# A change to a kernel

A Trainium2 kernel in raw Bass. Each change is traced through the code before it is run; then its result is given, and at the end why.

## The inputs

From the reference program:

~~~python
D_MODEL = 1024
BATCH = 1
SEQ = 256
DEPTH = 4
MEM_LEN = 256
N_MIXERS = 3
MIX_W = 3 * D_MODEL // 4
XATTN_HEADS = 4
XATTN_W = D_MODEL - MIX_W
XATTN_HD = XATTN_W // XATTN_HEADS
DA_HD = 64
DA_HEADS = MIX_W // (2 * DA_HD)
Q_BLOCK = 128
N_BUCKETS = 32
MAX_DISTANCE = 128
HG_DK = 128
HG_HEADS = MIX_W // HG_DK
HG_DV = MIX_W // HG_HEADS
HG_CHUNK = 64
CONV_W = 3
D_FF = ((8 * D_MODEL // 3 + 255) // 256) * 256
LN_EPS = 1e-5
ALPHA = (2 * DEPTH) ** 0.25
BETA = (8 * DEPTH) ** -0.25
N_ATTN = (DEPTH + 2) // 3
N_HGRN = (DEPTH + 1) // 3
N_CONV = DEPTH // 3
ATTN_IN = 3 * MIX_W + XATTN_W
HGRN_IN = 5 * MIX_W + XATTN_W
CONV_IN = 3 * MIX_W + XATTN_W
kernel_name = 'hybrid_diffattn_hgrn2_shortconv_encoder'
_drawn_inputs = setup_inputs
def setup_inputs(seed: int = 0) -> dict:
    key = jax.random.key(seed)
    ks = jax.random.split(key, 18)
    def nrm(k, shape, scale):
        return jax.random.normal(k, shape, jnp.float32) * scale
    return {
        'x': nrm(ks[0], (BATCH, SEQ, D_MODEL), 1.0),
        'mem': nrm(ks[1], (BATCH, MEM_LEN, D_MODEL), 1.0),
        'rel_bias': nrm(ks[2], (N_BUCKETS, DA_HEADS), 0.5),
        'attn_w_in': nrm(ks[3], (N_ATTN, D_MODEL, ATTN_IN), D_MODEL ** -0.5),
        'attn_lambda': nrm(ks[4], (N_ATTN, 4, DA_HD), 0.1),
        'attn_subln': 1.0 + nrm(ks[5], (N_ATTN, 2 * DA_HD), 0.02),
        'hgrn_w_in': nrm(ks[6], (N_HGRN, D_MODEL, HGRN_IN), D_MODEL ** -0.5),
        'hgrn_lower_bound': 1.0 + nrm(ks[7], (DEPTH, 2, MIX_W), 0.1),
        'hgrn_norm': 1.0 + nrm(ks[8], (N_HGRN, MIX_W), 0.02),
        'conv_w_in': nrm(ks[9], (N_CONV, D_MODEL, CONV_IN), D_MODEL ** -0.5),
        'conv_w': nrm(ks[10], (N_CONV, CONV_W, MIX_W), CONV_W ** -0.5),
        'mem_w_kv': nrm(ks[11], (DEPTH, D_MODEL, 2 * XATTN_W), D_MODEL ** -0.5),
        'w_o': nrm(ks[12], (DEPTH, D_MODEL, D_MODEL), BETA * D_MODEL ** -0.5),
        'ln_gain': 1.0 + nrm(ks[13], (DEPTH, 2, D_MODEL), 0.02),
        'ln_bias': nrm(ks[14], (DEPTH, 2, D_MODEL), 0.02),
        'ffn_w_up': nrm(ks[15], (DEPTH, D_MODEL, 2 * D_FF), D_MODEL ** -0.5),
        'ffn_conv': nrm(ks[16], (DEPTH, CONV_W, 2 * D_FF), CONV_W ** -0.5),
        'ffn_w_down': nrm(ks[17], (DEPTH, D_FF, D_MODEL), BETA * D_FF ** -0.5),
    }
def setup_inputs(seed=0):
    import zlib
    import numpy as np
    out = dict(_drawn_inputs(seed))
    spreads = {}
    factors = {'attn_subln': 8.0, 'hgrn_lower_bound': 8.0, 'hgrn_norm': 25.421}
    for name, (base, spread) in spreads.items():
        noise = np.random.default_rng([zlib.crc32(name.encode()), seed]).standard_normal(out[name].shape)
        drawn = base * np.exp(spread * noise) if base else spread * noise
        out[name] = __import__('jax').numpy.asarray(drawn.astype(out[name].dtype))
    for name, factor in factors.items():
        out[name] = (out[name] * factor).astype(out[name].dtype)
    return out
~~~

## The kernel

This version passes the check below. Parts that the changes do not touch are left out, as marked.

~~~python
import math
from contextlib import ExitStack
import numpy as np
import concourse.bass as bass
from concourse import mybir
P = 128
SEQ = 256
D = 1024
KT = D // P
TT = SEQ // P
DEPTH = 4
MIX = 768
HEADS = MIX // P
PAIRS = HEADS // 2
XH = 4
XHD = 64
XW = XH * XHD
HD = 64
NB = 32
MAXD = 128
DFF = 2816
GROUPS = DFF // (2 * P)
UPT = 2 * DFF // P
EPS = 1e-5
ALPHA = (2 * DEPTH) ** 0.25
UNIT = 8 * P
WARM_UP = 2
WARM_NORM = 6
RAW, SPLIT, AHEAD = 5, 5, 4
LEVELS = 8
ALU = mybir.AluOpType
ACT = mybir.ActivationFunctionType
# ... lines 33 to 35 left out
AX = mybir.AxisListType.X
def layer_kind(layer):
    return ("attn", "hgrn", "conv")[layer % 3]
def make_schedule():
    chunks, items = [], []
    rounded = set()
    def round_early(u):
        rounded.add(u)
        items.append(("hi", u))
    def split_units(u):
        items.extend([("lo", u)] if u in rounded else [("hi", u), ("lo", u)])
    late = []
    LATER = {"UA": "taps", "UB": "taps"}
    def chunk(form, role, layer, index, between=(), after=(), held=False, late_unit=False):
# ... lines 50 to 75 left out
    for layer in range(DEPTH):
        kind = layer_kind(layer)
        it = lambda name, *a: (name, layer, *a)
# ... lines 79 to 83 left out
        if kind == "attn":
            order = [("F", "QK", h) for h in range(HEADS)] + [("T", "V", 0), ("T2", "V", 1), ("T2", "V", 2)]
            at = {0: [it("xlog", 0), it("xlog", 1)], 1: [it("xexp", 0)],
                  2: [it("xexp", 1), it("xprob", 0), it("xswap", 0), it("xfetch", 0)],
                  3: [it("xprob", 1), it("xswap", 1), it("xfetch", 1)],
                  5: [it("log", 0), it("log", 1)], 6: [it("exp", 0)], 7: [it("exp", 1)],
                  8: [it("prob", 0), it("swap", 0)],
                  9: [it("prob", 1), it("swap", 1), it("fetch", 0), it("fetch", 1), it("log", 2), it("log", 3)],
                  10: [it("exp", 2)], 11: [it("exp", 3), it("prob", 2), it("swap", 2), it("fetch", 2), it("xpv", 0), it("xpv", 1)],
                  12: [it("prob", 3), it("swap", 3), it("fetch", 3), it("spread", 0)],
                  13: [it("spread", 1), it("log", 4), it("log", 5)],
                  14: [it("pv", 0), it("pv", 1), it("ms", 0), it("exp", 4)],
                  15: [it("tok", 0), ("seed", 2 * layer, 1), it("exp", 5), it("prob", 4)],
                  16: [it("spread", 2)], 17: [it("scale", 0), it("prob", 5), it("spread", 3)],
                  18: [it("pv", 2), it("pv", 3), it("turnw", 4)], 19: [it("turnw", 5), it("ms", 1), it("tok", 1)],
                  20: [it("pv", 4), it("pv", 5), it("scale", 1)], 21: [it("ms", 2), it("tok", 2)], 22: [it("scale", 2)]}
            at[14].append(("seed", 2 * layer, 0))
            if layer == 0:
                order[1:1] = [("F", "KM", 0), ("T", "VM", 0)]
                at = {h + 4: row for h, row in at.items()}
                at[5].append(("prepare",))
# ... lines 105 to 182 left out
def trunk_kernel(nc, stream, x, x_t, mem_t, rel_bias, ln, lam, subln, lower, hnorm, cconv, fconv,
# ... lines 184 to 192 left out
    role_ord, seen = {}, {}
    for c, (form, role, layer, index) in enumerate(chunks):
        role_ord[c] = seen.get(role, 0)
        seen[role] = role_ord[c] + 1
    sig_ord = {c: n for n, c in enumerate(c for c, ch in enumerate(chunks) if ch[1] in ("FF", "FB", "HQ", "HG"))}
    value_ord = {}
    for c, (form, role, layer, index) in enumerate(chunks):
# ... lines 200 to 202 left out
    ordinal, seen = {}, {}
    for pos, item in enumerate(items):
        ordinal[pos] = seen.get(item[0], 0)
        seen[item[0]] = ordinal[pos] + 1
# ... lines 207 to 213 left out
    logit_name = [i[0] for i in items if i[0] in ("xlog", "log")]
    head_logit = [n for n, name in enumerate(logit_name) if name == "log"]
    exp_ord = {pos: n for n, pos in enumerate(p for p, i in enumerate(items) if i[0] in ("xexp", "exp"))}
    logits_of = {item[1]: logit_ord[pos] + 1 for pos, item in enumerate(items) if pos in logit_ord}
    prob_pos = [pos for pos, i in enumerate(items) if i[0] in ("xprob", "prob")]
    prob_ord = {(items[pos][0][:-4],) + items[pos][1:]: n for n, pos in enumerate(prob_pos)}
    swap_count, swap_ord, turned_ord, seen = {}, {}, {}, {}
    for item in items:
        if item[0] in ("xswap", "swap"):
            n = prob_ord[("x" if item[0][0] == "x" else "",) + item[1:]]
            swap_count[n] = seen[n % 2] = seen.get(n % 2, 0) + 1
            swap_ord[n] = len(swap_ord) + 1
        elif item[0] == "turnw":
            n = prob_ord["", item[1], item[2]]
            turned_ord[n] = len(turned_ord) + 1
    def weights_of(item):
        return prob_ord[("x" if item[0][0] == "x" else "",) + item[1:]]
    EARLY_TURNS = {(m, 1) for m in range(2 * DEPTH - 1)}
    turn_ord = {}
    for item in items:
        if item[0] == "turn":
# ... lines 235 to 240 left out
    for pos, item in enumerate(items):
# ... lines 242 to 247 left out
            banks = ()
        elif name in ("turn", "xturn"):
            banks = (0, 1)
        elif (name == "early" and item[2] == 0 or name == "half" and item[2] == 0 and item[1] not in early) and (
                chunks[item[1]][1] in ("UA", "UB") or item[1] in xq_wide | qk_wide):
            banks = (proj_ord[item[1]] % 2,)
        elif name in ("turnw", "bias_rows"):
            banks = (0,)
        elif name == "scale" and layer_kind(item[1]) == "attn":
            banks = (item[2] % 2,)
        elif name == "pv" and item[2] == 4:
            banks = (0,)
        elif name == "hpv" and item[2] + 1 < PAIRS:
# ... lines 261 to 265 left out
        elif name in ("scale", "hpv") or (name == "pv" and item[2] % 2 == 0):
# ... lines 267 to 278 left out
    with ExitStack() as ctx:
        def sb(name, shape, dt=F32):
            return ctx.enter_context(nc.sbuf_tensor(name, shape, dt))
        def sem(name):
            return ctx.enter_context(nc.semaphore(name))
        PAIR = [ctx.enter_context(nc.psum_tensor(f"pair{b}", [P, 2, 512], F32)) for b in range(2)]
        PROJ, SIDE = [t[:, 0, :] for t in PAIR], [t[:, 1, :] for t in PAIR]
        ACC_PAIR = [ctx.enter_context(nc.psum_tensor(f"acc{b}", [P, 2, 512], F32)) for b in range(2)]
        ACC = [t[:, i, :] for t in ACC_PAIR for i in range(2)]
# ... lines 288 to 304 left out
        with ExitStack() as place:
            def here(name, shape, dt=F32):
                return place.enter_context(nc.sbuf_tensor(name, shape, dt))
            prob = here("prob", [P, 2, 2, 2, SEQ])
            xprobT = here("xprobT", [P, 4 * SEQ])
        with ExitStack() as place:
            gate = here("gate", [P, PAIRS, 512])
            OD = here("od", [P, PAIRS, 2, 2, P])
# ... lines 313 to 339 left out
        QD, KE, TOT = [[t[:, d] for d in range(2)] for t in (qd, ke, tot)]
        q0 = sb("q0", [P, HEADS, SEQ])
        ksum = sb("ksum", [P, HEADS, SEQ])
        DG = sb("dg", [P, PAIRS, 2, 2, P])
# ... lines 344 to 346 left out
        ident = sb("ident", [P, P])
# ... lines 348 to 373 left out
        def level_keys(p):
            return ex[:].rearrange("p a b c s -> p (a b c s)")[:, p * 512:(p + 1) * 512]
        def crossed(of, lower, start, count, b):
            other = HEADS * SEQ
            return bass.AP(tensor=of, offset=lower * other + start,
                           ap=[[2 * other, P], [2 * b, count // (2 * b)], [b + (1 - 2 * lower) * other, 2], [1, b]])
        def block_parts(of, p, b, upper, count):
            other = HEADS * SEQ
            return bass.AP(tensor=of, offset=2 * p * SEQ + upper * b,
                           ap=[[2 * other, P], [other + (1 - 2 * upper) * b, 2], [2 * b, SEQ // b],
                               [1 if count else 0, b]])
        def head_out(layer, p):
            return QD[0][:, 2 * p:2 * p + 2, :].rearrange("p h s -> p (h s)") if layer == 1 else a_out[:, p, :]
        def head_sq(layer, p):
            return QD[1][:, 2 * p:2 * p + 2, :].rearrange("p h s -> p (h s)") if layer == 1 else a_sq[:, p, :]
        raw_landed = [sem(f"raw_landed{i}") for i in range(RAW)]
        hi_ready, lo_ready, unit_done = sem("hi_ready"), sem("lo_ready"), sem("unit_done")
        first_hi, first_lo = sem("first_hi"), sem("first_lo")
        acc_done, seeded = sem("acc_done"), sem("seeded")
        x_landed = sem("x_landed")
        xT_landed = [sem(f"xT_landed{q}") for q in range(4)]
        first_landed = [sem(f"first_landed{u}") for u in range(4)]
        cut_hi, cut_lo = [{"x": sem(f"x_{name}"), "mem": sem(f"mem_{name}")} for name in ("hi", "lo")]
        mem_landed, ident_landed = [sem("mem_landed0"), sem("mem_landed1")], sem("ident_landed")
# ... lines 398 to 402 left out
        rows_done, rows_ready = sem("rows_done"), sem("rows_ready")
        xq_lower, qk_lower = sem("xq_lower"), sem("qk_lower")
        xq_ready, km_ready, vm_ready = sem("xq_ready"), sem("km_ready"), sem("vm_ready")
        qk_ready, v_ready, value_done = sem("qk_ready"), sem("v_ready"), sem("value_done")
        logits_done, max_ready, exp_ready = sem("logits_done"), sem("max_ready"), sem("exp_ready")
        xprob_ready, xprob_turned, xprobT_ready, swapped = sem("xprob_ready"), sem("xprob_turned"), sem("xprobT_ready"), sem("swapped")
        prob_ready, prob_turned, probT_ready = sem("prob_ready"), sem("prob_turned"), sem("probT_ready")
        head_landed = sem("head_landed")
        swap_stored = [sem(f"swap_stored{s}") for s in range(2)]
        swap_landed = [sem(f"swap_landed{s}") for s in range(2)]
        pv_done, xpv_done, sq_ready = sem("pv_done"), sem("xpv_done"), sem("sq_ready")
        ms_eps_ready, ms_r_ready, tok_ready = sem("ms_eps_ready"), sem("ms_r_ready"), sem("tok_ready")
        scale_done, scale_hi, scale_read, mix_ready, xmix_ready = sem("scale_done"), sem("scale_hi"), sem("scale_read"), sem("mix_ready"), sem("xmix_ready")
# ... lines 416 to 425 left out
        scratch = nc.dram_tensor("bias_scratch", [HEADS, 512], F32, kind="Internal").ap()
        swap_scratch = [nc.dram_tensor(f"swap_scratch{n}", [4, 4, 32, 256 if items[pos][0] == "xprob" else 128], F32, kind="Internal").ap()
# ... lines 428 to 434 left out
        SMALL = 16 * (len(small) - 4 + 1)
        def first_of(layer, roles):
            return next(c for c, ch in enumerate(chunks) if ch[2] == layer and ch[1] in roles)
        load_gains = {}
        for layer in range(DEPTH):
            load_gains[first_of(layer, ("XQ",)) + 8] = 2 * layer
            load_gains[first_of(layer, ("UA",)) + 8] = 2 * layer + 1
        def act_of(form, role, layer, index):
            if role in ("KM", "VM"):
                return [lambda k, s: memT_hi[:, k, s], lambda k, s: memT_lo[:, k, s]]
            if role == "WO":
                return [lambda k, s: mixT_hi[:, 2 * index[1] + k, s], lambda k, s: mixT_lo[:, 2 * index[1] + k, s]]
            if role == "DN":
                g = index[1] % 2
                return [lambda k, s: gT_hi[:, g, k, s], lambda k, s: gT_lo[:, g, k, s]]
            return [lambda k, s: xT_hi[:, k, s], lambda k, s: xT_lo[:, k, s]]
        def norms_before(layer, role):
            return 2 * layer + (1 if role in ("UA", "UB") else 0)
        def proj_read(n):
            c = proj_chunk[n]
            form, role, layer, index = chunks[c]
            u = role_ord[c]
            return {"XQ": lambda: (xq_ready, u + 1), "KM": lambda: (km_ready, u + 1), "VM": lambda: (vm_ready, u + 1),
                    "QK": lambda: (qk_ready, u + 1), "V": lambda: (v_ready, value_ord[layer, index] + 1),
                    "HV": lambda: (v_ready, value_ord[layer, index] + 1),
                    "UA": lambda: (hid_ready, 2 * u + 1), "UB": lambda: (hid_ready, 2 * u + 2),
                    "FF": lambda: (sig_ready, sig_ord[c] + 1), "FB": lambda: (sig_ready, sig_ord[c] + 1),
                    "HQ": lambda: (sig_used, sig_ord[c] + 1), "HG": lambda: (sig_used, sig_ord[c] + 1),
                    "CG": lambda: (prod_ready, u + 1), "CB": lambda: (gb_read, u + 1)}[role]()
        def values_of(layer, p):
            return value_ord[layer, 0 if p == 0 else 2] + 1
        def logits_read(n):
            return (exp_ready if logit_name[n] == "xlog" else max_ready), n + 1
        def side_read(b, n):
# ... lines 469 to 477 left out
            if name == "scale":
                return (mix_ready, PAIRS * item[1] + item[2] + 1) if layer_kind(item[1]) == "attn" else (scale_read, item[2] + 1)
            if name == "level":
                return (off_ready, item[2] + 1) if item[3] == LEVELS else (level_read[item[2]], item[3] + 1)
            if name in ("pv", "hpv"):
                return sq_ready, pair_ord[item[1], item[2] if name == "hpv" else item[2] // 2] + 1
            if name == "turnw":
                return probT_ready, turned_ord[prob_ord["", item[1], item[2]]]
            return {"bias_rows": rows_ready, "xpv": xmix_ready}[name], u + 1
        def scale_hi_count(layer, p):
            return sum(1 for i in items if i[0] == "scale" and layer_kind(i[1]) == "attn" and i[1:] <= (layer, p))
        def x_count(m, t, h):
            return 2 * (TT * m + t) + h + 1
        def ex_free(n):
            if n in swap_count:
                return swap_stored[n % 2], 64 * swap_count[n]
            return xprob_ready, items[prob_pos[n]][2] + 1
        def swap_source(n):
            s = n % 2
            return (ex[:, s] if items[prob_pos[n]][0] == "xprob" else prob[:, s, 1:2]).rearrange("p i t s -> p (i t s)")
        def swap_target(n):
            name, layer, h = items[prob_pos[n]]
            if name == "prob":
                place = a_sq[:, 1 + h % 2]
            elif h:
                place = xprobT[:]
            elif layer_kind(layer) == "attn":
                place = probT[:, 4:6].rearrange("p h t k s -> p (h t k s)")
            else:
                place = prob[:, 0].rearrange("p i t s -> p (i t s)")
            return place.rearrange("p (a e) -> p a e", a=4)
        def side_bank(pos, k=0):
            return SIDE[side_ord[pos, k][0]]
        def turn_bank(pos, b):
            return ACC[b] if items[pos][1:3] in EARLY_TURNS else side_bank(pos, b)
        def quarter(of, q):
            at = q % 2 * 512
            return of[:, q // 2, at:at + 512].rearrange("p (k s) -> p k s", k=2)
        def turn_parts(item):
            return range(2) if len(item) == 3 else item[3:]
        block = ctx.enter_context(nc.Block())
        @block.sync
        def _(sp):
            def load_unit(u):
                sp.dma_start(raw[:, u % RAW, :], stream[u // 2, :, (u % 2) * UNIT:(u % 2 + 1) * UNIT]).then_inc(
                    raw_landed[u % RAW], 16)
# ... lines 524 to 534 left out
            def load_bias():
                sp.dma_start(bias[:], bass.AP(tensor=scratch.tensor, offset=1,
                                              ap=[[1, P], [512, HEADS], [1, 384]])).then_inc(bias_landed, 16)
            def next_unit(u):
# ... lines 539 to 562 left out
                if u == RAW + 6:
                    sp.wait_ge(rows_ready, 1)
                    sp.dma_start(scratch, bias_rows[:]).then_inc(rows_out, 16)
                if u == RAW + 8:
                    sp.wait_ge(rows_out, 16)
# ... lines 568 to 571 left out
            for item in items:
# ... lines 573 to 577 left out
                elif name in ("xswap", "swap"):
                    n = weights_of(item)
                    sp.wait_ge(swapped, swap_ord[n])
                    for a in range(4):
                        rows = slice(32 * a, 32 * a + 32)
                        sp.dma_start(swap_scratch[n][a].rearrange("b i e -> i b e"), swap_source(n)[rows].rearrange(
                            "i (b e) -> i b e", b=4)).then_inc(swap_stored[n % 2], 16)
                elif name in ("xfetch", "fetch"):
                    n = weights_of(item)
                    if swap_count[n] > 1:
                        sp.wait_ge(swap_landed[n % 2], 16 * (swap_count[n] - 1))
                    if name == "fetch" and item[2] >= 2:
                        sp.wait_ge(head_landed, 4 * (item[1] // 3) + item[2] - 1)
                    if name == "xfetch" and item[2] and item[1]:
                        sp.wait_ge(xpv_done, 2 * item[1])
                    sp.wait_ge(swap_stored[n % 2], 64 * swap_count[n])
                    sp.dma_start(swap_target(n), swap_scratch[n].rearrange("a b i e -> (b i) a e")).then_inc(swap_landed[n % 2], 16)
            for t in range(TT):
                for h in range(2):
                    at = slice(h * 512, (h + 1) * 512)
                    sp.wait_ge(x_ready, x_count(2 * DEPTH - 1, t, h))
                    sp.dma_start(out_dram[:, t, at], x_tok[:, t, at]).then_inc(out_landed, 16)
            sp.wait_ge(out_landed, 16 * 2 * TT)
        @block.tensor
        def _(pe):
            def side(pos, k=0):
                b, n = side_ord[pos, k]
                if n:
                    pe.wait_ge(*side_read(b, n - 1))
                return SIDE[b]
            def logits_banks(pos):
                n = logit_ord[pos]
                if n >= 2:
                    pe.wait_ge(*logits_read(n - 2))
                return ACC[2 * (n % 2)], ACC[2 * (n % 2) + 1]
            HI, LO = [(w_hi, xT_hi), (w_hi, xT_lo)], [(w_lo, xT_hi)]
# ... lines 614 to 752 left out
                    def add(c, ks, t, h):
                        b_hi, b_lo = act_of(*chunks[c])
                        n, tok, dst, at = chunks[c][3][0], slice(t * P, (t + 1) * P), ACC[2 * t + h][:], slice(h * 512, h * 512 + 512)
                        for k in ks:
                            slot = (2 * c + k) % SPLIT
                            end = n == chunks_of_sum - 1 and k == 1
                            pe.matmul(dst, b_hi(k, tok), w_hi[:, slot, at], start=False, stop=False, skip_group_check=True)
                            pe.matmul(dst, b_hi(k, tok), w_lo[:, slot, at], start=False, stop=False, skip_group_check=True)
                            last = pe.matmul(dst, b_lo(k, tok), w_hi[:, slot, at], start=False, stop=end, skip_group_check=True)
                        return last
# ... lines 763 to 783 left out
            def idle_work(count):
                for _ in range(count):
                    pe.matmul(ACC[0][:], zeros[:, 0:P], zeros[:], start=True, stop=True)
# ... lines 787 to 789 left out
            for pos, item in enumerate(items):
# ... lines 791 to 843 left out
                elif name == "xturn":
                    n = prob_ord["x", item[1], item[2]]
                    pe.wait_ge(xprob_ready, ordinal[pos] + 1)
                    for i in range(2):
                        bank = side(pos, i)
                        for k in range(2):
                            for t in range(TT):
                                last = pe.transpose(bank[:, k * SEQ + t * P:k * SEQ + (t + 1) * P],
                                                    prob[:, n % 2, i, t, k * P:(k + 1) * P], ident[:])
                        last.then_inc(xprob_turned, 1)
                elif name == "turnw":
                    layer, h = item[1:]
                    n = prob_ord["", layer, h]
                    if ordinal[pos] == 0:
                        pe.wait_ge(ident_landed, 16)
                    pe.wait_ge(prob_ready, ordinal[pos] + 1)
                    bank = side(pos)
                    for k in range(2):
                        for t in range(TT):
                            last = pe.transpose(bank[:, k * SEQ + t * P:k * SEQ + (t + 1) * P],
                                                prob[:, n % 2, 0, t, k * P:(k + 1) * P], ident[:])
                    last.then_inc(prob_turned, 1)
                elif name == "xpv":
                    layer, pr = item[1:]
                    u = ordinal[pos]
                    n = weights_of(item)
                    if n in swap_count:
                        pe.wait_ge(swap_landed[n % 2], 16 * swap_count[n])
                        weights = swap_target(n).rearrange("p a (i t k j) -> p i k t a j", i=2, t=2, k=2)
                    else:
# ... lines 874 to 877 left out
                    for k in range(2):
                        for i in range(2):
                            last = pe.matmul(bank[64 * i:64 * i + 64, 0:SEQ].rearrange("p (t a j) -> p t a j", t=2, a=4),
                                             vm[:, k, (2 * pr + i) * XHD:(2 * pr + i + 1) * XHD],
                                             weights[:, i, k], start=(k == 0), stop=(k == 1))
                    last.then_inc(xpv_done, 1)
                elif name == "pv":
                    layer, h = item[1:]
                    n = weights_of(item)
                    if n in turned_ord:
                        pe.wait_ge(probT_ready, turned_ord[n])
                    else:
                        pe.wait_ge(head_landed, 4 * (layer // 3) + h + 1)
                    pe.wait_ge(v_ready, values_of(layer, h // 2))
                    bank = side(pos) if h % 2 == 0 else side_bank(pv_pos[layer, h // 2])
                    for t in range(TT):
                        at = ((h % 2) * TT + t) * P
                        for k in range(2):
                            last = pe.matmul(bank[:, at:at + P], probT[:, h, t, k, :],
# ... lines 897 to 913 left out
                elif name == "scale":
                    layer, p = item[1:]
                    if ordinal[pos] == 0:
                        pe.wait_ge(ident_landed, 16)
                    pe.wait_ge(tok_ready, ordinal[pos] + 1)
                    bank = side(pos)
                    for j in range(4):
# ... lines 921 to 948 left out
        def _(act):
            def round_unit(u):
                act.wait_ge(raw_landed[u % RAW], 16 * (u // RAW + 1))
                if u >= SPLIT:
                    act.wait_ge(unit_done, u - SPLIT + 1)
                nc.scalar.activation(w_hi[:, u % SPLIT, :], raw[:, u % RAW, :], ACT.Copy).then_inc(hi_ready, 1)
# ... lines 955 to 1054 left out
            for pos, item in enumerate(items):
# ... lines 1056 to 1082 left out
                elif name == "turn":
                    what, t = item[1:3]
                    n = turn_ord[what, t]
                    for b in turn_parts(item):
                        act.wait_ge(turned, 2 * n + b + 1)
                        nc.scalar.activation(xT_hi[:, 4 * b:4 * b + 4, t * P:(t + 1) * P],
                                             turn_bank(pos, b)[:].rearrange("p (k s) -> p k s", k=4),
                                             ACT.Copy).then_inc(turn_hi, 1)
                elif name == "seed":
                    m, t = item[1], item[2]
# ... lines 1093 to 1098 left out
                    for h in range(2):
# ... lines 1100 to 1103 left out
                        nc.scalar.activation(ACC[2 * t + h][:], x_tok[:, t, h * 512:(h + 1) * 512], ACT.Copy,
                                             scale=ALPHA).then_inc(seeded, 1)
                elif name == "bias_rows":
                    act.wait_ge(rows_done, 1)
                    nc.scalar.activation(bias_rows[:], side_bank(pos)[0:HEADS, :], ACT.Copy).then_inc(
                        rows_ready, 1)
                elif name in ("xexp", "exp"):
# ... lines 1111 to 1123 left out
                elif name == "xturn":
                    for i in range(2):
                        act.wait_ge(xprob_turned, 2 * ordinal[pos] + i + 1)
                        if item[2]:
                            act.wait_ge(xpv_done, 2 * item[1] + 1)
                        nc.scalar.activation(xprobT[:, i * 512:(i + 1) * 512], side_bank(pos, i)[:], ACT.Copy).then_inc(xprobT_ready, 1)
                elif name == "turnw":
                    act.wait_ge(prob_turned, ordinal[pos] + 1)
                    nc.scalar.activation(probT[:, item[2]], side_bank(pos)[:].rearrange(
                        "p (k t s) -> p t k s", k=2, t=2), ACT.Copy).then_inc(probT_ready, 1)
                elif (name == "pv" and item[2] % 2) or name == "hpv":
                    p = item[2] // 2 if name == "pv" else item[2]
                    act.wait_ge(pv_done, pair_ord[item[1], p] + 1)
                    bank = side_bank(pv_pos[item[1], p])
                    nc.scalar.activation(head_out(item[1], p), bank[:], ACT.Copy)
                    for j in range(4):
# ... lines 1140 to 1143 left out
                elif name == "scale" and layer_kind(item[1]) == "attn":
                    layer, p = item[1:]
                    act.wait_ge(scale_done, ordinal[pos] + 1)
                    nc.scalar.activation(mixT_hi[:, 2 * p:2 * p + 2, :], side_bank(pos)[:].rearrange("p (a s) -> p a s", a=2),
                                         ACT.Copy, scale=sub_gain[:, min(layer, 1):min(layer, 1) + 1]).then_inc(scale_hi, 1)
                elif name == "keys":
                    p, n = item[2], item[3]
# ... lines 1151 to 1155 left out
                    nc.scalar.activation(level_keys(p).rearrange("p (n two b) -> p n two b", two=2, b=b),
                                         crossed(ke, 0, 2 * p * SEQ, 512, b), ACT.Copy).then_inc(keys_ready[p], 1)
                elif name == "level" and item[3] == LEVELS:
                    p = item[2]
                    act.wait_ge(level_done[p], LEVELS + 1)
                    nc.scalar.activation(OD[:, p], side_bank(pos)[:].rearrange(
                        "p (i k s) -> p i k s", i=2, k=2), ACT.Copy).then_inc(off_ready, 1)
        @block.vector
        def _(dve):
            v = nc.vector
            steps = [0]
            def link(ins):
                steps[0] += 1
                ins.then_inc(dve_step, 1)
                dve.wait_ge(dve_step, steps[0])
            def lo_unit(u):
                dve.wait_ge(hi_ready, u + 1)
                if u >= SPLIT:
                    dve.wait_ge(unit_done, u - SPLIT + 1)
                v.tensor_tensor(w_lo[:, u % SPLIT, :], raw[:, u % RAW, :], w_hi[:, u % SPLIT, :].bitcast(F32),
                                ALU.subtract).then_inc(lo_ready, 1)
            def split(hi, lo, src, done):
                link(v.tensor_copy(hi, src))
                v.tensor_tensor(lo, src, hi.bitcast(F32), ALU.subtract).then_inc(done, 1)
            def taps(dst, src, weights):
                for i in range(len(dst)):
                    last = v.scalar_tensor_tensor(dst[i][:, 1:SEQ], src[i][:, 0:SEQ - 1], weights(0, i),
                                                  dst[i][:, 1:SEQ], ALU.mult, ALU.add)
                link(last)
                for i in range(len(dst)):
                    last = v.scalar_tensor_tensor(dst[i][:, 0:SEQ - 1], src[i][:, 1:SEQ], weights(2, i),
                                                  dst[i][:, 0:SEQ - 1], ALU.mult, ALU.add)
                return last
            def two(ap):
                return ap.rearrange("p (a s) -> p a s", a=2)
# ... lines 1191 to 1232 left out
            def first_queries(c):
                p, bank = chunks[c][3], PROJ[proj_ord[c] % 2]
                dve.wait_ge(sig_ready, sig_ord[c] + 1)
                v.scalar_tensor_tensor(q0[:, 2 * p:2 * p + 2, :], two(bank[:]), P ** -0.5, two(sig[:, 0, :]), ALU.mult,
                                       ALU.mult).then_inc(sig_used, 1)
            def outgate(c):
                dve.wait_ge(sig_ready, sig_ord[c] + 1)
                v.tensor_tensor(gate[:, chunks[c][3], :], PROJ[proj_ord[c] % 2][:], sig[:, 0, :], ALU.mult).then_inc(sig_used, 1)
            def key_sums(layer, p):
                mine = slice(2 * p, 2 * p + 2)
                dve.wait_ge(sig_used, sig_ord[first_of(layer, ("FF",)) + 3 * p + 1] + 1)
                v.tensor_tensor(ksum[:, mine, :], KE[0][:, mine, :], KE[1][:, mine, :], ALU.add).then_inc(fw_ready[p], 1)
            def queries(layer, p, d):
                mine = slice(2 * p, 2 * p + 2)
                dve.wait_ge(sig_used, sig_ord[first_of(layer, ("FF",)) + 3 * p + 2] + 1)
                v.tensor_tensor(QD[d][:, mine, :], q0[:, mine, :], two(TOT[d][:, 512 * p:512 * p + 512]), ALU.mult).then_inc(
                    fw_ready[p], 1)
# ... lines 1250 to 1266 left out
            def grow_blocks(p, n):
                b = 2 ** (n - 1)
                def parts(of, upper, count):
                    return block_parts(of, p, b, upper, count)
                dve.wait_ge(fw_ready[p], 3 * n)
                v.tensor_tensor(parts(ke, 0, b), parts(ke, 0, b), parts(tot, 1, 0), ALU.mult).then_inc(fw_ready[p], 1)
                v.tensor_tensor(parts(qd, 1, b), parts(qd, 1, b), parts(tot, 0, 0), ALU.mult).then_inc(fw_ready[p], 1)
                dve.wait_ge(fw_ready[p], 3 * n + 2)
                whole = bass.AP(tensor=tot, offset=2 * p * SEQ, ap=[[2 * HEADS * SEQ, P], [HEADS * SEQ, 2], [2 * b, SEQ // b]])
                lower = bass.AP(tensor=tot, offset=2 * p * SEQ + b, ap=[[2 * HEADS * SEQ, P], [HEADS * SEQ, 2], [2 * b, SEQ // b]])
                v.tensor_tensor(whole, whole, lower, ALU.mult).then_inc(fw_ready[p], 1)
# ... lines 1278 to 1306 left out
            for pos, item in enumerate(items):
# ... lines 1308 to 1359 left out
                elif name == "norm":
                    m, t = item[1], item[2]
                    dve.wait_ge(gains_landed, 16 * (m + 1))
                    def centre(h):
                        at = slice(h * 512, (h + 1) * 512)
                        link(v.scalar_tensor_tensor(y_tok[:, t, at], ACC[2 * t + h][:], mean_var[:, t, 0:1], gains[:, 0, at],
                                                    ALU.subtract, ALU.mult))
                    def scale(h):
                        at = slice(h * 512, (h + 1) * 512)
                        v.scalar_tensor_tensor(x_tok[:, t, at], y_tok[:, t, at], rstd[:, t:t + 1], gains[:, 1, at],
                                               ALU.mult, ALU.add).then_inc(x_ready, 1)
                    centre(0)
                    dve.wait_ge(rstd_ready, TT * m + t + 1)
                    scale(0)
                    centre(1)
# ... lines 1375 to 1393 left out
                elif name in ("xprob", "prob"):
                    n = weights_of((name.replace("prob", "swap"),) + item[1:])
                    s = n % 2
                    dve.wait_ge(exp_ready, n + 1)
                    if n >= 2:
                        before, layer, h = items[prob_pos[n - 2]]
                        if before == "prob" and n - 2 in swap_count:
                            dve.wait_ge(swap_stored[s], 64 * swap_count[n - 2])
                        elif before == "prob":
                            dve.wait_ge(prob_turned, turned_ord[n - 2])
                        elif n - 2 not in swap_count:
                            dve.wait_ge(xprob_turned, 2 * h + 2)
                        elif h == 0 and layer_kind(layer) != "attn":
                            dve.wait_ge(xpv_done, 2 * layer + 1)
                    link(v.reciprocal(row_inv[:, s, :], row_sum[:, s, :]))
                    if name == "xprob":
# ... lines 1410 to 1417 left out
                    else:
# ... lines 1419 to 1421 left out
                            last = v.tensor_scalar(prob[:, s, 1, t, :], ex[:, s, 0, t, :], row_inv[:, s, t:t + 1], None,
                                                   ALU.mult)
                        link(last)
                        for t in range(TT):
                            last = v.scalar_tensor_tensor(prob[:, s, 0, t, :], ex[:, s, 1, t, :], row_inv[:, s, 2 + t:3 + t],
                                                          prob[:, s, 1, t, :], ALU.mult, ALU.add)
                        if n in swap_count:
                            link(last)
                        else:
                            last.then_inc(prob_ready, 1)
                elif name in ("xswap", "swap"):
                    n = weights_of(item)
                    of = prob[:, n % 2] if name == "xswap" else prob[:, n % 2, 0:1]
                    v.transpose(swap_source(n).rearrange("p (b c j) -> p c b j", b=4, j=32),
                                of.rearrange("p i t (k b j) -> p (i t k) b j", k=2, j=32)).then_inc(swapped, 1)
                elif name == "xpv":
                    kt = 2 * PAIRS + item[2]
                    dve.wait_ge(xpv_done, ordinal[pos] + 1)
                    split(mixT_hi[:, kt, :], mixT_lo[:, kt, :], side_bank(pos)[:, 0:SEQ], xmix_ready)
                elif name == "ms":
                    p = item[2]
                    dve.wait_ge(sq_ready, ordinal[pos] + 1)
                    v.tensor_scalar(ms_eps[:, p, :], ms_sum[:, p, :], 1.0 / P, EPS, ALU.mult, ALU.add).then_inc(
                        ms_eps_ready, 1)
                elif name == "tok":
                    layer, p = item[1:]
                    dve.wait_ge(ms_r_ready, ordinal[pos] + 1)
                    rows = head_out(layer, p).rearrange("p (j e) -> p j e", j=4)
                    v.tensor_tensor(rows, rows, ms_r[:, p, :].rearrange("p (j one) -> p j one", one=1).broadcast_to([P, 4, P]),
                                    ALU.mult).then_inc(tok_ready, 1)
                elif name == "scale":
                    layer, p = item[1:]
                    dve.wait_ge(scale_done, ordinal[pos] + 1)
                    bank = side_bank(pos)
                    if layer_kind(layer) == "attn":
# ... lines 1457 to 1487 left out
        def _(pool):
            steps = [0]
            def link(ins):
                steps[0] += 1
                ins.then_inc(pool_step, 1)
                pool.wait_ge(pool_step, steps[0])
            for pos, item in enumerate(items):
                name = item[0]
                if name == "stats":
                    m, t = item[1], item[2]
                    pool.wait_ge(var_ready, TT * m + t + 1)
                    if m == 0 and t == 0:
                        pool.wait_ge(consts_ready, 3)
                    nc.gpsimd.tensor_tensor(rstd[:, t:t + 1], var_eps[:, t:t + 1], minus_half[:, 0:1], ALU.pow).then_inc(
                        rstd_ready, 1)
                elif name == "ms":
                    p, u = item[2], ordinal[pos]
                    pool.wait_ge(ms_eps_ready, u + 1)
                    nc.gpsimd.tensor_tensor(ms_r[:, p, :], ms_eps[:, p, :], minus_half[:], ALU.pow).then_inc(ms_r_ready, 1)
                elif name == "spread":
                    n = prob_ord["", item[1], item[2]]
                    pool.wait_ge(swap_landed[n % 2], 16 * swap_count[n])
                    nc.gpsimd.tensor_copy(probT[:, item[2]].rearrange("p t k (a j) -> p (t k) a j", a=4),
                                          swap_target(n).rearrange("p a (c j) -> p c a j", j=32)).then_inc(head_landed, 1)
def stream_layout(inputs):
    chunks, _ = make_schedule()
    stream = np.empty((len(chunks), P, 2 * UNIT), np.float32)
    def tiles(w, cols):
        for i, col in enumerate(cols):
            yield i, w[:, col:col + P].reshape(KT, P, P).transpose(1, 0, 2).reshape(P, KT * P)
    for c, (form, role, layer, index) in enumerate(chunks):
        j = layer // 3
        w_in = {"attn": "attn_w_in", "hgrn": "hgrn_w_in", "conv": "conv_w_in"}[layer_kind(layer)]
        w = {"KM": "mem_w_kv", "VM": "mem_w_kv", "WO": "w_o", "UA": "ffn_w_up", "UB": "ffn_w_up",
             "DN": "ffn_w_down"}.get(role)
        w = inputs[w][layer] if w else inputs[w_in][j]
        if form == "O":
            stream[c] = w[index[1] * 256:(index[1] + 1) * 256].reshape(2, P, D).transpose(1, 0, 2).reshape(P, 2 * UNIT)
            continue
        col = {"KM": 0, "VM": XW, "XQ": w.shape[1] - XW, "V": 2 * MIX + 256 * (1 if form == "T2" else index), "HV": MIX + 256 * (1 if form == "T2" else index),
               "HQ": 256 * index, "HG": 2 * MIX + 256 * index, "FF": 3 * MIX + 256 * index,
               "FB": 4 * MIX + 256 * index, "CB": 256 * index, "UA": 256 * index, "UB": DFF + 256 * index}.get(role)
        if form == "T2":
            rows = slice((index - 1) * 512, index * 512)
            stream[c] = w[rows, col:col + 512].reshape(4, P, 512).transpose(1, 0, 2).reshape(P, 2 * UNIT)
            continue
        if form == "T":
            stream[c] = w[:, col:col + 256].reshape(KT, P, 256).transpose(1, 0, 2).reshape(P, 2 * UNIT)
            continue
        cols = {"QK": (P * index, MIX + P * index), "CG": (MIX + P * index, 2 * MIX + P * index)}.get(role)
        if c < 2:
            for i, first in enumerate(cols or (col, col + P)):
                block = w[:, first:first + P].reshape(2, KT // 2, P, P).transpose(2, 0, 1, 3)
                for h in range(2):
                    stream[h].reshape(P, 2, KT // 2, 2, P)[:, c, :, i] = block[:, h]
            continue
        for i, tile in tiles(w, cols or (col, col + P)):
            stream[c, :, i * KT * P:(i + 1) * KT * P] = tile
    return stream
def features_first(tokens):
    return tokens.reshape(SEQ, KT, P).transpose(2, 1, 0).reshape(P, KT * SEQ)
# ... lines 1549 to 1564 left out
    return np.eye(P, dtype=np.float32), onehot, masks
def kernel(**inputs):
# ... lines 1567 to 1569 left out
    ident, onehot, masks = shape_constants()
# ... lines 1571 to 1584 left out
    args = {k[3:]: nc.dram_tensor(k, v.shape, mybir.dt.from_np(v.dtype), kind="ExternalInput").ap()
            for k, v in arrays.items()}
    out = nc.dram_tensor("out_0", (1, SEQ, D), F32, kind="ExternalOutput").ap()
# ... lines 1588 to 1591 left out
~~~

## The check

Each version is built for the chip and then run in the instruction-level simulator with its race detector on. The run must end, and the outputs must be finite and agree with the reference within bounds. A version can fail by a data race, a semaphore race, a deadlock, NaN or inf, wrong values, a read of memory that it has not written, or a refusal by the build. The simulator fills memory that was never written with NaN and refuses most reads of bytes that still belong to an earlier tile.

## Change 1, to the kernel above

~~~diff
--- before.py
+++ after.py
@@ -92,10 +92,10 @@
                   10: [it("exp", 2)], 11: [it("exp", 3), it("prob", 2), it("swap", 2), it("fetch", 2), it("xpv", 0), it("xpv", 1)],
                   12: [it("prob", 3), it("swap", 3), it("fetch", 3), it("spread", 0)],
                   13: [it("spread", 1), it("log", 4), it("log", 5)],
-                  14: [it("pv", 0), it("pv", 1), it("ms", 0), it("exp", 4)],
-                  15: [it("tok", 0), ("seed", 2 * layer, 1), it("exp", 5), it("prob", 4)],
-                  16: [it("spread", 2)], 17: [it("scale", 0), it("prob", 5), it("spread", 3)],
-                  18: [it("pv", 2), it("pv", 3), it("turnw", 4)], 19: [it("turnw", 5), it("ms", 1), it("tok", 1)],
+                  14: [it("pv", 0), it("pv", 1), it("ms", 0), it("exp", 4), it("prob", 4), it("swap", 4), it("tok", 0),
+                       it("exp", 5), it("prob", 5), it("swap", 5)],
+                  15: [("seed", 2 * layer, 1)], 16: [it("spread", 2)], 17: [it("scale", 0), it("spread", 3), it("fetch", 4)],
+                  18: [it("pv", 2), it("pv", 3), it("fetch", 5), it("spread", 4)], 19: [it("ms", 1), it("tok", 1), it("spread", 5)],
                   20: [it("pv", 4), it("pv", 5), it("scale", 1)], 21: [it("ms", 2), it("tok", 2)], 22: [it("scale", 2)]}
             at[14].append(("seed", 2 * layer, 0))
             if layer == 0:
@@ -217,15 +217,12 @@
     logits_of = {item[1]: logit_ord[pos] + 1 for pos, item in enumerate(items) if pos in logit_ord}
     prob_pos = [pos for pos, i in enumerate(items) if i[0] in ("xprob", "prob")]
     prob_ord = {(items[pos][0][:-4],) + items[pos][1:]: n for n, pos in enumerate(prob_pos)}
-    swap_count, swap_ord, turned_ord, seen = {}, {}, {}, {}
+    swap_count, swap_ord, seen = {}, {}, {}
     for item in items:
         if item[0] in ("xswap", "swap"):
             n = prob_ord[("x" if item[0][0] == "x" else "",) + item[1:]]
             swap_count[n] = seen[n % 2] = seen.get(n % 2, 0) + 1
             swap_ord[n] = len(swap_ord) + 1
-        elif item[0] == "turnw":
-            n = prob_ord["", item[1], item[2]]
-            turned_ord[n] = len(turned_ord) + 1
     def weights_of(item):
         return prob_ord[("x" if item[0][0] == "x" else "",) + item[1:]]
     EARLY_TURNS = {(m, 1) for m in range(2 * DEPTH - 1)}
@@ -251,7 +248,7 @@
         elif (name == "early" and item[2] == 0 or name == "half" and item[2] == 0 and item[1] not in early) and (
                 chunks[item[1]][1] in ("UA", "UB") or item[1] in xq_wide | qk_wide):
             banks = (proj_ord[item[1]] % 2,)
-        elif name in ("turnw", "bias_rows"):
+        elif name == "bias_rows":
             banks = (0,)
         elif name == "scale" and layer_kind(item[1]) == "attn":
             banks = (item[2] % 2,)
@@ -406,7 +403,6 @@
         qk_ready, v_ready, value_done = sem("qk_ready"), sem("v_ready"), sem("value_done")
         logits_done, max_ready, exp_ready = sem("logits_done"), sem("max_ready"), sem("exp_ready")
         xprob_ready, xprob_turned, xprobT_ready, swapped = sem("xprob_ready"), sem("xprob_turned"), sem("xprobT_ready"), sem("swapped")
-        prob_ready, prob_turned, probT_ready = sem("prob_ready"), sem("prob_turned"), sem("probT_ready")
         head_landed = sem("head_landed")
         swap_stored = [sem(f"swap_stored{s}") for s in range(2)]
         swap_landed = [sem(f"swap_landed{s}") for s in range(2)]
@@ -481,8 +477,6 @@
                 return (off_ready, item[2] + 1) if item[3] == LEVELS else (level_read[item[2]], item[3] + 1)
             if name in ("pv", "hpv"):
                 return sq_ready, pair_ord[item[1], item[2] if name == "hpv" else item[2] // 2] + 1
-            if name == "turnw":
-                return probT_ready, turned_ord[prob_ord["", item[1], item[2]]]
             return {"bias_rows": rows_ready, "xpv": xmix_ready}[name], u + 1
         def scale_hi_count(layer, p):
             return sum(1 for i in items if i[0] == "scale" and layer_kind(i[1]) == "attn" and i[1:] <= (layer, p))
@@ -587,7 +581,7 @@
                     if swap_count[n] > 1:
                         sp.wait_ge(swap_landed[n % 2], 16 * (swap_count[n] - 1))
                     if name == "fetch" and item[2] >= 2:
-                        sp.wait_ge(head_landed, 4 * (item[1] // 3) + item[2] - 1)
+                        sp.wait_ge(head_landed, HEADS * (item[1] // 3) + item[2] - 1)
                     if name == "xfetch" and item[2] and item[1]:
                         sp.wait_ge(xpv_done, 2 * item[1])
                     sp.wait_ge(swap_stored[n % 2], 64 * swap_count[n])
@@ -851,18 +845,6 @@
                                 last = pe.transpose(bank[:, k * SEQ + t * P:k * SEQ + (t + 1) * P],
                                                     prob[:, n % 2, i, t, k * P:(k + 1) * P], ident[:])
                         last.then_inc(xprob_turned, 1)
-                elif name == "turnw":
-                    layer, h = item[1:]
-                    n = prob_ord["", layer, h]
-                    if ordinal[pos] == 0:
-                        pe.wait_ge(ident_landed, 16)
-                    pe.wait_ge(prob_ready, ordinal[pos] + 1)
-                    bank = side(pos)
-                    for k in range(2):
-                        for t in range(TT):
-                            last = pe.transpose(bank[:, k * SEQ + t * P:k * SEQ + (t + 1) * P],
-                                                prob[:, n % 2, 0, t, k * P:(k + 1) * P], ident[:])
-                    last.then_inc(prob_turned, 1)
                 elif name == "xpv":
                     layer, pr = item[1:]
                     u = ordinal[pos]
@@ -883,11 +865,7 @@
                     last.then_inc(xpv_done, 1)
                 elif name == "pv":
                     layer, h = item[1:]
-                    n = weights_of(item)
-                    if n in turned_ord:
-                        pe.wait_ge(probT_ready, turned_ord[n])
-                    else:
-                        pe.wait_ge(head_landed, 4 * (layer // 3) + h + 1)
+                    pe.wait_ge(head_landed, HEADS * (layer // 3) + h + 1)
                     pe.wait_ge(v_ready, values_of(layer, h // 2))
                     bank = side(pos) if h % 2 == 0 else side_bank(pv_pos[layer, h // 2])
                     for t in range(TT):
@@ -1127,10 +1105,6 @@
                         if item[2]:
                             act.wait_ge(xpv_done, 2 * item[1] + 1)
                         nc.scalar.activation(xprobT[:, i * 512:(i + 1) * 512], side_bank(pos, i)[:], ACT.Copy).then_inc(xprobT_ready, 1)
-                elif name == "turnw":
-                    act.wait_ge(prob_turned, ordinal[pos] + 1)
-                    nc.scalar.activation(probT[:, item[2]], side_bank(pos)[:].rearrange(
-                        "p (k t s) -> p t k s", k=2, t=2), ACT.Copy).then_inc(probT_ready, 1)
                 elif (name == "pv" and item[2] % 2) or name == "hpv":
                     p = item[2] // 2 if name == "pv" else item[2]
                     act.wait_ge(pv_done, pair_ord[item[1], p] + 1)
@@ -1397,10 +1371,8 @@
                     dve.wait_ge(exp_ready, n + 1)
                     if n >= 2:
                         before, layer, h = items[prob_pos[n - 2]]
-                        if before == "prob" and n - 2 in swap_count:
+                        if before == "prob":
                             dve.wait_ge(swap_stored[s], 64 * swap_count[n - 2])
-                        elif before == "prob":
-                            dve.wait_ge(prob_turned, turned_ord[n - 2])
                         elif n - 2 not in swap_count:
                             dve.wait_ge(xprob_turned, 2 * h + 2)
                         elif h == 0 and layer_kind(layer) != "attn":
@@ -1425,10 +1397,7 @@
                         for t in range(TT):
                             last = v.scalar_tensor_tensor(prob[:, s, 0, t, :], ex[:, s, 1, t, :], row_inv[:, s, 2 + t:3 + t],
                                                           prob[:, s, 1, t, :], ALU.mult, ALU.add)
-                        if n in swap_count:
-                            link(last)
-                        else:
-                            last.then_inc(prob_ready, 1)
+                        link(last)
                 elif name in ("xswap", "swap"):
                     n = weights_of(item)
                     of = prob[:, n % 2] if name == "xswap" else prob[:, n % 2, 0:1]
@@ -1507,6 +1476,8 @@
                 elif name == "spread":
                     n = prob_ord["", item[1], item[2]]
                     pool.wait_ge(swap_landed[n % 2], 16 * swap_count[n])
+                    if item[2] >= 4:
+                        pool.wait_ge(xpv_done, 2 * item[1] + 1)
                     nc.gpsimd.tensor_copy(probT[:, item[2]].rearrange("p t k (a j) -> p (t k) a j", a=4),
                                           swap_target(n).rearrange("p a (c j) -> p c a j", j=32)).then_inc(head_landed, 1)
 def stream_layout(inputs):
~~~

### Trace

Step 1. The hunks in order.
- Schedule: heads 4 and 5 lose `turnw`. Row 14 gains `prob`/`swap` 4 and 5, row 17 `fetch 4`, row 18 `fetch 5` and `spread 4`, row 19 `spread 5`.
- `turned_ord` goes.
- `turnw` leaves the SIDE bank 0 list.
- Semaphores `prob_ready`, `prob_turned`, `probT_ready` go.
- The `turnw` case in `side_read` goes.
- SP `fetch` wait: factor 4 becomes `HEADS` = 6.
- PE `turnw` goes, with its waits on `ident_landed` and `prob_ready`.
- PE `pv` always waits for `head_landed`.
- ACT `turnw` goes.
- DVE `prob` always waits for `swap_stored` behind an earlier `prob`.
- DVE `prob` always ends in `link(last)`.
- Pool `spread` for heads 4 and 5 waits for `xpv_done`. The buffers are `prob`, `probT[:, 4:6]` and `a_sq[:, 1:3]`.

Step 2. Numbering. In layer 0 the probabilities are x0, x1, then heads 0 to 5, so n = 0..7. Even slots have n = 0, 2, 4, 6 with `swap_count` 1, 2, 3, 4; odd slots have the same. Head 4 is n = 6, slot 0, count 4; head 5 is n = 7, slot 1, count 4. `spread` for head 4 waits for `swap_landed[0]` >= 64. The fetch before it in that slot must have landed first (`swap_landed` >= 48), so every increment is accounted for. Only one fetch per slot is in flight.

Step 3. `head_landed`. Each attention layer has six spreads, in head order on Pool. Layer 0 ends at 6. Layer 3 starts with item[1] // 3 = 1, so `pv` head 0 waits for 7 and head 5 for 12. `fetch 4` waits for 6*0 + 4 - 1 = 3, which is spread 2; `fetch 5` waits for 4, which is spread 3. The factor matches six spreads, so these counts are right.

Step 4. Does `prob 4` overwrite bytes still being stored? n - 2 = 4 is head 2, whose `prob` is slot 0. The line `dve.wait_ge(swap_stored[s], 64 * swap_count[n - 2])` asks for 192, which includes the four stores of head 2. Head 5 waits likewise for head 3. The transpose of `swap 4` reads `prob[:, 0, 0:1]` and writes `prob[:, 0, 1:2]`; `link(last)` orders the writes before the read, as the Trainium skill requires for a read after a write on VectorE. The stores wait for `swapped` >= `swap_ord[n]`. Closed.

Step 5. `probT[:, 4:6]`. It is the target of the xfetch of x0 in attention layers and is read by `xpv 0`. Pool now writes `probT[:, 4]` in `spread 4`. Is `xpv 0` finished? The new wait is `xpv_done` >= 2*layer + 1: 1 in layer 0, 7 in layer 3. Two xpv per layer give 6 before layer 3, so 7 means its `xpv 0`. The increment sits on the last matmul. That wait closes it, and Pool's order carries it to `spread 5`.

Step 6. Removed waits. `turnw` carried a first PE wait on `ident_landed`; `scale` with ordinal 0 has its own, and it stands in row 17. The SIDE bank sequence is recomputed from `items`, so no count from `turnw` remains in the printed lines. The next layer's xprob 0 (n = 8) looks back at head 4 and waits for `swap_stored[0]` >= 256, which is reached.

Step 7. Can the queues block each other? SP's `swap 4` waits for DVE, which waits for ACT's `exp 4`, whose logits come from row 13. `exp 4` stands behind ACT's `pv 1`, which needs heads 0 and 1 only, spread in rows 12 and 13. `fetch 4` needs `spread 2` in row 16, whose data was fetched in row 11. `fetch 5` needs `spread 3`, fetched in row 12. `spread 4` needs the row 17 fetch and `xpv 0` of row 11. No cycle in the printed lines; `next_unit` and the body of ACT's `exp` are left out in part.

Step 8. The landing place. `swap_target` for "prob" gives `a_sq[:, 1 + h % 2]`: head 4 goes to `a_sq[:, 1]`, head 5 to `a_sq[:, 2]`. The slices were used by heads 2 and 3 too. `fetch 4` waits for spread 2, the last Pool reader of `a_sq[:, 1]`; `fetch 5` waits for spread 3, the last reader of `a_sq[:, 2]`. Pool reuse is ordered.

Step 9. Who else uses `a_sq`? `head_sq(layer, p)` returns `a_sq[:, p, :]` in layers 0 and 3. ACT, for an odd `pv`, copies the bank to `head_out` and then runs a loop of four whose body is left out. `head_sq` supplies the square's destination and `sq_ready` follows. Pair 1 (heads 2 and 3, row 18) therefore uses `a_sq[:, 1]`, exactly the target of `fetch 4`.

Step 10. What orders ACT's pair 1 against head 4? ACT waits for `pv_done` of pair 1. PE's `pv 3` waits for `head_landed` >= 4, meaning spreads 0 to 3. `spread 4` would be count 5, which nobody asks for before `pv 4` in row 20. So ACT's access does not follow the read by `spread 4`, nor the landing of `fetch 4`. In the other direction, `fetch 4` waits for `swap_landed[0]` >= 48, `head_landed` >= 3 and `swap_stored[0]` >= 256. None comes from ACT's pair 1. Pool's `spread 4` waits for `swap_landed[0]` and `xpv_done` only; neither depends on `sq_ready` of pair 1. `fetch 4` (row 17) and the pair's squares (row 18) can run together.

Step 11. Was this open before? Heads 2 and 3 were the last to land there, and `pv 2` and `pv 3` require their spreads before `pv_done` of pair 1. That chain covered the squares. Head 4 now lands in the same slice with no such chain.

Step 12. The other pairs. Pair 0 uses `a_sq[:, 0]`, which no fetch touches. Pair 2 uses `a_sq[:, 2]`; `pv 5` waits for `head_landed` >= 6, so both late spreads precede its squares. Only pair 1 is exposed, in layer 0 and again in layer 3.

Step 13. Forecast. The semaphore counts, the `probT` reuse and the `prob` slots hold. The fault is in `a_sq[:, 1]`: ACT's square output for pair 1 against the DMA write of `fetch 4` and the Pool read of `spread 4`. If the square lands between fetch and spread, head 4's weights are also wrong. The missing order exists on every schedule, so the race detector should report it first. The left-out loop body is the one uncertainty, although the existence and indexing of `head_sq` point to this use.

Verdict before the run: it fails with a data race (chance of passing: 7 in 100).

### Result

The version failed with a data race.

~~~text
RaceCondition: Single-core race (core 0)
WRITE(a_sq) without proper synchronization with prior op WRITE(a_sq) that updates swap_landed0 to 64, but this WRITE only waited on swap_landed0 >= 48. The prior op is SDMA packets on HWDGE queue of SP (qSPDynamicHW) engines 0,1,2,3,4,5,6,7,8,9,10,11,12,13,14,15 (#94 on engine 0).
Prior Instruction I-199 :  SP DMACopy wait:S[swap_stored0]>=256 out=[dt.float32@a_sq_set+512:[[1536, 128], [128, 4], [1, 128]]] in=[dt.float32@swap_scratch6_set:[[128, 128], [16384, 4], [1, 128]]] queue=qSPDynamicHW mode=Copy oob_is_err=True cce_op=AluOpType.bypass single_packet=False ant_dge_precooked=True  update:S[swap_landed0]+=16
Current Instruction I-9526 : ACT Activation out=[dt.float32@a_sq_set+512:[[1536, 128], [1, 128]], dt.float32@ms_sum_set+4:[[12, 128], [1, 1]]] in=[dt.float32@pair1_set+512:[[1024, 128], [1, 128]], 0, 1, 0] func=ActivationFunctionType.Square 
~~~

## Trying a fix

Steps 9 to 11 found this fault. The message's prior op is `fetch 4` writing `a_sq` at offset 512, slice 1, and raising `swap_landed0` to 64. ACT's Square for pair 1 writes that slice knowing only 48, the landing of head 2. Landing heads 4 and 5 in slice 2, in turn, avoids it.

~~~diff
--- before.py
+++ after.py
@@ -96,5 +96,5 @@
                        it("exp", 5), it("prob", 5), it("swap", 5)],
                   15: [("seed", 2 * layer, 1)], 16: [it("spread", 2)], 17: [it("scale", 0), it("spread", 3), it("fetch", 4)],
-                  18: [it("pv", 2), it("pv", 3), it("fetch", 5), it("spread", 4)], 19: [it("ms", 1), it("tok", 1), it("spread", 5)],
+                  18: [it("pv", 2), it("pv", 3), it("spread", 4), it("fetch", 5)], 19: [it("ms", 1), it("tok", 1), it("spread", 5)],
                   20: [it("pv", 4), it("pv", 5), it("scale", 1)], 21: [it("ms", 2), it("tok", 2)], 22: [it("scale", 2)]}
             at[14].append(("seed", 2 * layer, 0))
@@ -493,5 +493,5 @@
             name, layer, h = items[prob_pos[n]]
             if name == "prob":
-                place = a_sq[:, 1 + h % 2]
+                place = a_sq[:, 2 if h >= 4 else 1 + h % 2]
             elif h:
                 place = xprobT[:]
@@ -582,5 +582,5 @@
                         sp.wait_ge(swap_landed[n % 2], 16 * (swap_count[n] - 1))
                     if name == "fetch" and item[2] >= 2:
-                        sp.wait_ge(head_landed, HEADS * (item[1] // 3) + item[2] - 1)
+                        sp.wait_ge(head_landed, HEADS * (item[1] // 3) + (item[2] if item[2] >= 4 else item[2] - 1))
                     if name == "xfetch" and item[2] and item[1]:
                         sp.wait_ge(xpv_done, 2 * item[1])
~~~

Slice 1 is left to pair 1. `fetch 4` waits for `spread 3`, the last reader of slice 2, and `fetch 5` for `spread 4`; pair 2's squares follow all six spreads through `pv 5`. In layer 0 the waits are 1, 2, 4 and 5, in layer 3 each is 6 more. Both new waits point to earlier items, so a deadlock is unlikely. The main risk is another fault hidden in left-out lines, such as the waits of `seed` or `exp`. Chance of passing: 85 in 100.

The patched version passed the check.

The run confirms the new landing place and its waits in both attention layers; the patched version was not run on a chip. The patch cures the fault: heads 4 and 5 no longer touch pair 1's slice. It gives up the overlap of `fetch 5` with `spread 4`. "Slice 1 is left to pair 1" holds only after `spread 2`, as heads 0 and 2 still land there. Making `fetch 4` wait for pair 1's `sq_ready`, behind `pv 3`, is another place to mend, which was not tried. The swap of the two items was not tested alone.

## Why change 1 failed

The code's rule: a DMA write and another engine's write to the same slice of `a_sq` need a chain of waits in one direction. In the original kernel heads 4 and 5 went through `turnw`, so heads 2 and 3 landed last, and their `pv` waited for their spreads. On a chip, squares falling between the landing and `spread 4` would replace head 4's weights, depending on timing; the Trainium skill's DMA page makes the completion semaphore the ordering a kernel author has.

The trace in hindsight. The forecast was right, and by the real cause. Steps 9 and 10 decided it: the `head_sq` index against `swap_target`, then `head_landed` >= 4 reaching only spreads 0 to 3. Step 9 inferred the squares' destination from the name `head_sq`, with the loop body left out; the message's Square on `a_sq` settles that. Step 12 clears pair 2 because `pv 5` waits for both late spreads, and the patched version leans on the same wait when it lands head 4 in slice 2. It passed with the rest of the change in place, which agrees with steps 2 to 8 on `swap_landed`, `probT` and `prob`. Layer 3, named in step 12, is not shown by the message.

To carry over. When a change sends more transfers through a landing slice that doubles as scratch for another engine, list every access to that slice, write-only outputs included. Check that each other use either waits for the last read of what the new transfer landed, or is finished before that transfer is issued; a wait for the landing alone leaves that read open to a later write.
